# A change to a kernel

A Trainium2 kernel in raw Bass. Each change is traced through the code before it is run; then its result is given, and at the end why.

## The inputs

From the reference program:

~~~python
D_MODEL = 1024
BATCH = 1
SEQ = 512
DEPTH = 2
DEC_BATCH = 8
DEC_SEQ = 8
PAST_LEN = 4096
PAGE_SIZE = 128
N_MIXERS = 2
N_MLSTM = (DEPTH + 1) // 2
N_S5 = DEPTH // 2
M_HEADS = 8
QK_DIM = D_MODEL // 2
V_DIM = D_MODEL
DK = QK_DIM // M_HEADS
DV = V_DIM // M_HEADS
MLSTM_CHUNK = 64
IN_COLS = 2 * QK_DIM + 2 * V_DIM + 2 * M_HEADS
S5_GROUP = 16
S5_GROUPS = D_MODEL // S5_GROUP
S5_STATE = 64
DT_MIN = 0.001
DT_MAX = 0.1
D_FF = 4 * D_MODEL
EPS = 1e-6
kernel_name = "mlstm_s5_hybrid_decode_step"
~~~

The reference program's inputs, by name, type and shape:

~~~text
x_prompt: float32 [1, 512, 1024]
x_sample: float32 [8, 8, 1024]
state_mlstm_C: float32 [1, 8, 8, 64, 128]
state_mlstm_n: float32 [1, 8, 8, 64]
state_mlstm_m: float32 [1, 8, 8]
state_s5_re: float32 [1, 8, 64, 64]
state_s5_im: float32 [1, 8, 64, 64]
norm_mix_g: float32 [2, 1024]
norm_ffn_g: float32 [2, 1024]
norm_final_g: float32 [1024]
mlstm_w_in: float32 [1, 1024, 3088]
mlstm_b_i: float32 [1, 8]
mlstm_b_f: float32 [1, 8]
mlstm_head_norm_g: float32 [1, 1024]
mlstm_w_out: float32 [1, 1024, 1024]
s5_lambda_re: float32 [1, 64, 64]
s5_lambda_im: float32 [1, 64, 64]
s5_log_dt: float32 [1, 64]
s5_b_re: float32 [1, 64, 64, 16]
s5_b_im: float32 [1, 64, 64, 16]
s5_c_re: float32 [1, 64, 16, 64]
s5_c_im: float32 [1, 64, 16, 64]
s5_d: float32 [1, 1024]
s5_w_glu: float32 [1, 1024, 2048]
ffn_w_up: float32 [2, 1024, 4096]
ffn_w_down: float32 [2, 4096, 1024]
~~~

## The kernel

This version passes the check below. Parts that the changes do not touch are left out, as marked.

~~~python
from contextlib import ExitStack
import numpy as np
import concourse.bass as bass
from concourse import mybir
ALU = mybir.AluOpType
ACT = mybir.ActivationFunctionType
F32 = mybir.dt.float32
F32R = mybir.dt.float32r
P = 128
D = 1024
KT = D // P
B = 8
T = 8
TS = B * T
L = 512
N = TS + L
HN = N // 2
COLS = N // T
# ... lines 19 to 26 left out
GC = 16
SP = 64
GP = G // 2
EPS = 1e-6
PAD = (T - 1) * GC
TAPS = PAD + T * GC
# ... lines 33 to 38 left out
I_GLU = 97
# ... lines 40 to 42 left out
def build(nc, x_prompt, x_sample, st_C, st_n, st_m, st_re, st_im, g_mix, g_ffn, g_fin, w_in, b_i, b_f,
          g_head, w_out, lam_re, lam_im, log_dt, b_re, b_im, c_re, c_im, s5_d, w_glu, w_up, w_down,
          y_prompt, y_sample, p_C, p_n, p_m, p_re, p_im, s_C, s_n, s_m, s_re, s_im):
    d_taps = nc.dram_tensor("d_taps", (D, TAPS), F32, kind="Internal").ap()
    d_u = nc.dram_tensor("d_u", (D, T, COLS), F32, kind="Internal").ap()
    d_y = nc.dram_tensor("d_y", (D, T, COLS), F32, kind="Internal").ap()
# ... lines 49 to 53 left out
    ctx = ExitStack()
    with ctx:
        def sb(name, shape, dt=F32, stack=None):
            return (stack or ctx).enter_context(nc.sbuf_tensor(name, shape, dt))
# ... lines 58 to 68 left out
        s5s = sb("s5s", [P, 7, GP])
        cT = sb("cT", [P, 2, GP, GC])
# ... lines 71 to 76 left out
        A_RE, A_IM, CF_RE, CF_IM, MAG8, COS8, SIN8 = range(7)
# ... lines 78 to 81 left out
        with ExitStack() as late_taps:
            late = sb("late", [P, 2, KT, N], stack=late_taps)
# ... lines 84 to 90 left out
        with ExitStack() as mixer:
            qkvo = sb("qkvo", [P, 25, N], stack=mixer)
            with ExitStack() as lam:
# ... lines 94 to 97 left out
                craw = sb("craw", [P, 2, KT, 2, SP], stack=lam)
# ... lines 99 to 102 left out
            Kblk = sb("Kblk", [TS, 2, B, DK], stack=mixer)
# ... lines 104 to 108 left out
            MB = sb("MB", [TS, B], stack=mixer)
            st5 = sb("st5", [P, 8, 5], stack=mixer)
            Is = sb("Is", [TS, E1], stack=mixer)
        with ExitStack() as s5_mem:
            EC = sb("EC", [P, GP, SP], stack=s5_mem)
            ES = sb("ES", [P, GP, SP], stack=s5_mem)
            bb = sb("bb", [P, 2, GP, GC], stack=s5_mem)
            PW = sb("PW", [P, 3, T + 1, GP], stack=s5_mem)
            CA = sb("CA", [P, 2, GP, T + 1, GC], stack=s5_mem)
# ... lines 118 to 120 left out
            h0 = sb("h0", [P, 2, B, GP], stack=s5_mem)
            with ExitStack() as ffn_mem:
# ... lines 123 to 125 left out
                braw = sb("braw", [P, 2, GP, GC], stack=ffn_mem)
                braw_row = braw[:, 1].rearrange("p g c -> p (g c)")
                dsel = braw_row[:, 96:112]
                dterm = braw[:, 0, 0:KT, :]
                ptmp = sb("ptmp", [P, 2, N], stack=ffn_mem)
            rowsel = ptmp[:, 0, 0:11 * GC]
# ... lines 132 to 139 stand in the diff
            with ExitStack() as glu_mem:
                gbuf = sb("gbuf", [P, N], stack=glu_mem)
                sbuf = sb("sbuf", [P, N], stack=glu_mem)
                tb2 = sb("tb2", [P, N], stack=glu_mem)
                ys = sb("ys", [TS, D], stack=glu_mem)
        E = qkvo[:, 16 - KT:16, :].rearrange("p a n -> p (a n)")[:, 0:2688].rearrange("p (s n) -> p s n", s=2)
# ... lines 146 to 148 left out
            Vtok = sb("Vtok", [P, 5, H, E1], stack=att)
            Ktok = sb("Ktok", [P, 5, 4, P], stack=att)
            Cst = sb("Cst", [P, 2, 4, E1], stack=att)
        with ExitStack() as s5_a:
            U2 = sb("U2", [P, G, COLS], stack=s5_a)
# ... lines 154 to 164 stand in the diff
            ktap = sb("ktap", [P, KT, TAPS], stack=taps_mem)
        with ExitStack() as fin_mem:
            xf = sb("xf", [P, KT, N], stack=fin_mem)
            ybuf = sb("ybuf", [P, NB, D], stack=fin_mem)
        finished = [ys] + [ybuf[:, i] for i in range(NB)]
        ps = ctx.enter_context(nc.psum_tensor("ps", [P, 8, 512], F32))
# ... lines 171 to 178 left out
        def sems(names):
            return [ctx.enter_context(nc.semaphore(n)) for n in names.split()]
        (x_in, vec_in, lam_in, craw_in, nrow_in, gate_in, b_in, st5_in) = sems(
            "x_in vec_in lam_in craw_in nrow_in gate_in b_in st5_in")
        (dve_step, act_step, pool_step) = sems(
            "dve_step act_step pool_step")
        (const_done, xt_done, x_ready, vec_pe, vec_ready, lam_pe, lam_act, lam_dve, craw_pe, craw_ready) = sems(
            "const_done xt_done x_ready vec_pe vec_ready lam_pe lam_act lam_dve craw_pe craw_ready")
        (whi_done, w_ready, slab_done) = sems(
            "whi_done w_ready slab_done")
        (sq_done, sq0_done, sq7_done, acc_done, xhi_done, xg_ready, stat_done, rms_done, R_ready) = sems(
            "sq_done sq0_done sq7_done acc_done xhi_done xg_ready stat_done rms_done R_ready")
        (scaled, squared, hhi_done, hid_ready) = sems(
            "scaled squared hhi_done hid_ready")
        (gate_pe, gate_act, am_ready, q4_clear, q4_ready, m_ready, dec_rhs, tk_pe, ex_ready) = sems(
            "gate_pe gate_act am_ready q4_clear q4_ready m_ready dec_rhs tk_pe ex_ready")
        (att_const, kv_done, kv_act, kv_dve, osig_act, osig_ready, us_done, us_arg, us_exp, es_ready) = sems(
            "att_const kv_done kv_act kv_dve osig_act osig_ready us_done us_arg us_exp es_ready")
        (u_done, s_done, exp_done, p_done, p_masked) = sems(
            "u_done s_done exp_done p_done p_masked")
        (qblk_ready, ncol_ready, pv_done, ot_act, ot_ready, ssq_done, ms_ready, rstd_ready, htok_ready,
         ht_done, hf_ready) = sems(
            "qblk_ready ncol_ready pv_done ot_act ot_ready ssq_done ms_ready rstd_ready htok_ready ht_done "
            "hf_ready")
        (kws_ready, upa_done, upb_done, cb_done, c_new, n_pe, n_rows) = sems(
            "kws_ready upa_done upb_done cb_done c_new n_pe n_rows")
        (bb_done, pool_pre, taps_done, kt_act, taps_set, taps_out, h0_act) = sems(
# ... lines 206 to 220 stand in the diff
            def link(self, ins):
                self.n += 1
                ins.then_inc(self.own, 1)
                self.eng.wait_ge(self.own, self.n)
        def load_slab(sp, base, j, src):
            s = base % 2
            if base >= 2:
                sp.wait_ge(w_ready, base - 1 + 2 * j)
            sp.dma_start(raw[:, s], src).then_inc(raw_in[s], 16)
        def split_hi(act, base, j):
            s = base % 2
            if base >= 2:
                act.wait_ge(slab_done, base - 1 + 2 * j)
            act.wait_ge(raw_in[s], 16 * (base // 2 + 1) + 16 * j)
            nc.scalar.activation(whi[:, s], raw[:, s], ACT.Copy).then_inc(whi_done, 1)
        def split_lo(dve, base, j):
            s = base % 2
            dve.wait_ge(whi_done, base + 1 + 2 * j)
            nc.vector.tensor_tensor(wlo[:, s], raw[:, s], whi[:, s].bitcast(F32),
                                    ALU.subtract).then_inc(w_ready, 1)
        def product(pe, base, j, rhs, ready=None, ks=range(KT)):
            s = base % 2
            hi, lo = rhs
            if 0 in ks:
                pe.wait_ge(w_ready, base + 1 + 2 * j)
                if base >= 2:
                    pe.wait_ge(ps_free[s], base // 2 + j)
# ... lines 248 to 255 left out
            if KT - 1 in ks:
                last.then_inc(slab_done, 1)
# ... lines 258 to 267 left out
        def inv_rms(dve, n):
            dve.wait_ge(rms_done, n + 1)
            nc.vector.reciprocal(R[:], R[:]).then_inc(R_ready, 1)
# ... lines 271 to 275 left out
        X_SLABS = {1: (I_OUT, 1), 2: (I_FFN[0] + 56, 1), 3: (I_GLU + 1, 2), 4: (I_FFN[1] + 56, 1)}
        def wait_x(eng, stage, q, j=0):
            if stage == 0:
                eng.wait_ge(x_ready, q + 1)
            else:
                base, step = X_SLABS[stage]
                base += step * q
                eng.wait_ge(ps_free[base % 2], base // 2 + 1 + step * j)
# ... lines 284 to 288 left out
        def prep_lo(dve, k, n, v):
            dve.wait_ge(xhi_done, KT * n + 1 + k)
            nc.vector.scalar_tensor_tensor(tile(xg_lo, k), tile(x, k), gain(v, k), tile(xg_hi, k).bitcast(F32),
                                           ALU.mult, ALU.subtract).then_inc(xg_ready, 1)
        sq0 = (sqb[:], qkvo[:, 23])
        ACC0 = (0, 8, 16, 23, 31, 38)
        def square_sums(pool, stage):
# ... lines 296 to 299 left out
            for k in range(1, ACC0[stage + 1] - n0):
# ... lines 301 to 305 left out
                    sq = sqb[:]
                else:
                    pool.wait_ge(sq0_done, k)
                    sq = sq0[k % 2]
                nc.gpsimd.tensor_tensor(acc[:], acc[:], sq, ALU.add).then_inc(acc_done, 1)
# ... lines 311 to 317 stand in the diff
        OFF = [0, 512, 1024, 896]
        block = ctx.enter_context(nc.Block())
        @block.sync
        def _(sp):
            sp.dma_start(xtok[0:TS, 0, :], x_sample.rearrange("b t d -> (b t) d")).then_inc(x_in, 16)
# ... lines 323 to 330 left out
            with nc.allow_non_contiguous_dma(reason="80 numbers"):
                sp.dma_start(gs[:, M0:M0 + B], st_m[0].rearrange("b h -> h b")).then_inc(gate_in, 16)
                sp.dma_start(gs[:, BI:BI + 1], b_i.rearrange("a h -> h a")).then_inc(gate_in, 16)
                sp.dma_start(gs[:, BF:BF + 1], b_f.rearrange("a h -> h a")).then_inc(gate_in, 16)
            for ri, a in enumerate((c_re, c_im)):
                for dup in range(2):
                    sp.dma_start(craw[:, ri, :, dup, :],
# ... lines 338 to 347 left out
            def load_state(h):
                s = h % 2
                if h < 2:
                    sp.wait_ge(slab_done, 25)
                else:
                    sp.wait_ge(c_out[s], 16 * 3 * (h // 2))
                for b2 in range(2):
                    sp.dma_start(Cst[b2 * DK:(b2 + 1) * DK, s, :, 0:DV],
                                 st_C[0, b2::2, h].rearrange("b d e -> d b e")).then_inc(c_in[s], 16)
# ... lines 357 to 359 left out
            with nc.allow_non_contiguous_dma(reason="72 numbers"):
                sp.dma_start(s_m[0].rearrange("b h -> h b"), gs[:, MPT:MPT + B]).then_inc(out_done, 16)
                sp.dma_start(p_m[0].rearrange("b h -> h b"), gs[:, MPT + B:MPT + B + 1]).then_inc(out_done, 16)
            for h in range(H):
                s = h % 2
                sp.wait_ge(c_new, h + 1)
                for b2 in range(2):
                    sp.dma_start(s_C[0, b2::2, h].rearrange("b d e -> d b e"),
                                 Cst[b2 * DK:(b2 + 1) * DK, s, :, 0:DV]).then_inc(c_out[s], 16)
                sp.dma_start(p_C[0, 0, h], CP[:, s, :]).then_inc(c_out[s], 16)
# ... lines 370 to 399 left out
            for s in range(2):
                sp.wait_ge(c_out[s], 16 * 3 * 4)
            for ri, a in enumerate((b_re, b_im)):
                for g2 in range(2):
                    sp.dma_start(braw[g2 * SP:(g2 + 1) * SP, ri],
                                 a[0].rearrange("(a b) p c -> b p a c", b=2)[g2]).then_inc(b_in, 16)
            for hf in range(2):
                for ri, a in enumerate((st_re, st_im)):
                    sp.dma_start(srow[:, 2 * ri + hf, :],
# ... lines 409 to 415 stand in the diff
                                 d_u.rearrange("(g c) t b -> t c g b", c=GC)[T - 1 - i, :, g]).then_inc(u2_in[half], 16)
            for k in range(KT):
                if k < 6:
# ... lines 419 to 425 stand in the diff
                sp.dma_start(d_u[k * P:(k + 1) * P].rearrange("p t b -> p (t b)"), unat[:, k]).then_inc(u_out, 16)
# ... lines 427 to 445 stand in the diff
                for k in groups[n]:
                    if k >= 2:
                        sp.wait_ge(gel_done, k - 1)
                    if k == 1:
                        sp.wait_ge(r2_pe, 1)
# ... lines 451 to 458 stand in the diff
                    sp.dma_start(d_y[first * P:(last + 1) * P].rearrange("(g c) t b -> t c g b", c=GC)[i],
                                 U2[i * GC:(i + 1) * GC, 8 * first:8 * last + 8, :]).then_inc(y2_out[n % 2], 16)
                fetch_y(n)
            for i in range(2):
                load_slab(sp, I_GLU + 2 + i, 0, slab_glu[:, :, P + D * (1 - i):2 * P + D * (1 - i)])
            sp.wait_ge(ssend_rows, 1)
            for hf in range(2):
                for ri, a in enumerate((s_re, s_im)):
                    sp.dma_start(a[0].rearrange("b (a g) p -> (b a) (g p)", g=2)[hf * P:(hf + 1) * P],
                                 srow[:, 2 * ri + hf, :]).then_inc(out_done, 16)
            for ri, a in enumerate((p_re, p_im)):
                sp.dma_start(a[0, 0].rearrange("(a g) p -> a (g p)", g=2), prow[ri * GP:(ri + 1) * GP, :]).then_inc(out_done, 16)
            with sp.Fori(0, 6) as j:
                for i in range(2):
                    load_slab(sp, I_GLU + 4 + i, j, slab_glu[:, :, bass.ds(2 * P + D * (1 - i) + j * P, P)])
# ... lines 474 to 481 left out
            sp.wait_ge(c_out[0], 16 * 3 * 4)
            sp.wait_ge(c_out[1], 16 * 3 * 4)
        @block.gpsimd
        def _(pool):
# ... lines 486 to 506 left out
            own.link(nc.gpsimd.affine_select(out=MB[:], in_=MB[:], compare_op=ALU.is_ge, fill=0.0, base=0,
                                             pattern=[[-T, B]], channel_multiplier=1))
            own.link(nc.gpsimd.affine_select(out=MB[:], in_=MB[:], compare_op=ALU.is_ge, fill=0.0, base=T - 1,
                                             pattern=[[T, B]], channel_multiplier=-1))
            own.link(nc.gpsimd.tensor_copy(Msk[:].rearrange("s (b t) -> s b t", b=B),
                                           MB[:].unsqueeze(2).to_broadcast([TS, B, T])))
            nc.gpsimd.affine_select(out=Msk[:], in_=Msk[:], compare_op=ALU.is_ge, fill=0.0, base=0,
                                    pattern=[[1, TS]], channel_multiplier=-1).then_inc(att_const, 1)
            pool.wait_ge(slab_done, 25)
            nc.gpsimd.memset(Vtok[:, :, :, DV:E1], 1.0).then_inc(att_const, 1)
            pool.wait_ge(osig_act, 1)
            for h in range(H):
                nc.gpsimd.tensor_scalar(qkvo[:, 16 + h], qkvo[:, 16 + h], 1.0, 0.5, ALU.add, ALU.mult).then_inc(osig_ready, 1)
# ... lines 520 to 527 left out
            def n_column(h):
                pool.wait_ge(c_in[h % 2], 32 * (h // 2 + 1))
# ... lines 530 to 532 left out
            nc.gpsimd.tensor_tensor(es, es, Msk[:].unsqueeze(1).to_broadcast([TS, H, TS]), ALU.mult).then_inc(es_ready, 1)
# ... lines 534 to 545 left out
            def keys(h):
# ... lines 547 to 549 left out
                kc = slice(h % 2 * DK, (h % 2 + 1) * DK)
                own.link(nc.gpsimd.tensor_tensor(Kws[0:TS, s, 0, :], Ktok[0:TS, 0, h // 2, kc],
                                                 EX[0:TS, 0, h:h + 1].to_broadcast([TS, DK]), ALU.mult))
                own.link(nc.gpsimd.tensor_tensor(Kws[:, s, 1:5, :], Ktok[:, 1:5, h // 2, kc],
                                                 EX[:, 1:5, h:h + 1].to_broadcast([P, NB, DK]), ALU.mult))
                nc.gpsimd.tensor_tensor(Kblk[:, s], Kws[0:TS, s, 0, :].unsqueeze(1).to_broadcast([TS, B, DK]),
                                        MB[:].unsqueeze(2).to_broadcast([TS, B, DK]), ALU.mult).then_inc(kws_ready, 1)
# ... lines 557 to 583 left out
            for s in range(2):
                pool.wait_ge(c_out[s], 16 * 3 * 4)
# ... lines 586 to 625 left out
            pool.wait_ge(slab_done, I_FFN[0] + 56)
# ... lines 627 to 633 left out
            def gains(k):
# ... lines 635 to 640 left out
                if k:
                    pool.wait_ge(gs_ready, k)
                if k >= 2:
                    pool.wait_ge(gt_done, k - 1)
# ... lines 645 to 649 left out
                t(im, im, tmp, ALU.add).then_inc(gs_ready, 1)
# ... lines 651 to 654 left out
            nc.gpsimd.tensor_tensor(own_tap, own_tap, dterm, ALU.add).then_inc(taps_set, 1)
            gains(1)
            own.link(nc.gpsimd.memset(rowsel, 0.0))
            nc.gpsimd.memset(rowsel[:, 7 * GC:8 * GC], 1.0).then_inc(row_sel, 1)
# ... lines 659 to 661 left out
            nc.gpsimd.memset(rho[:], 0.0).then_inc(s5_set, 1)
            for k in range(2, KT):
                gains(k)
            pool.wait_ge(h_ready, KT)
            pool.wait_ge(gt_done, KT)
            pool.wait_ge(gs_ready, KT)
# ... lines 668 to 680 left out
        def _(act):
# ... lines 682 to 720 left out
            nc.scalar.activation(gs[:, DEC:DEC + B], gs[:, DEC:DEC + B], ACT.Exp).then_inc(gate_act, 1)
# ... lines 722 to 732 left out
            nc.scalar.activation(dcy[DK:P], ps[DK:P, 6, 0:64].rearrange("p (h b c) -> p h b c", h=H, c=2)[:, :, :, 1],
                                 ACT.Copy).then_inc(ex_ready, 1)
            act.wait_ge(ps_free[0], 12)
            act.wait_ge(ps_free[1], 11)
# ... lines 737 to 739 left out
            act.wait_ge(ps_free[1], 12)
            act.wait_ge(ps_free[0], 13)
            nc.scalar.activation(qkvo[:, 22:24, :], qkvo[:, 22:24, :], ACT.Tanh, scale=0.5).then_inc(osig_act, 1)
            for i in range(0, 12, 2):
                act.wait_ge(kv_done, i + 1)
                r = 2 * (i % 4)
                if i < 4:
                    nc.scalar.activation(Ktok[:, 1:5, i, :], ps[:, r, :].rearrange("p (i c) -> p i c", i=NB), ACT.Copy)
                    nc.scalar.activation(Ktok[0:TS, 0, i, :], ps[0:TS, r + 1, 0:P], ACT.Copy).then_inc(kv_act, 1)
                else:
                    nc.scalar.activation(Vtok[:, 1:5, i - 4, 0:DV], ps[:, r, :].rearrange("p (i c) -> p i c", i=NB), ACT.Copy)
                    nc.scalar.activation(Vtok[0:TS, 0, i - 4, 0:DV], ps[0:TS, r + 1, 0:P], ACT.Copy).then_inc(kv_act, 1)
# ... lines 752 to 760 left out
            def head_hi(h):
                act.wait_ge(hf_ready, h + 1)
                nc.scalar.activation(hid_hi[:, h], qkvo[:, 16 + h], ACT.Copy).then_inc(hhi_done, 1)
# ... lines 764 to 766 left out
            for h in range(H + 1):
# ... lines 768 to 776 left out
                if h < H:
# ... lines 778 to 780 left out
                    nc.scalar.activation(OT[:, 1:4, :], ps[:, 4, 0:3 * E1].rearrange("p (i c) -> p i c", i=3), ACT.Copy)
                    nc.scalar.activation(OT[:, 4, :], ps[:, 5, 0:E1], ACT.Copy)
                    nc.scalar.activation(Is[:], ps[0:TS, 5, 2 * E1:3 * E1], ACT.Copy, scale=EX[0:TS, 0, 64 + h:65 + h]).then_inc(ot_act, 1)
# ... lines 784 to 786 left out
            nc.scalar.activation(TK[0:32, 0, :], ps[0:32, 6, 256:384], ACT.Copy)
            nc.scalar.activation(TK[0:H, 1, 0:DK], ps[0:H, 7, 0:DK], ACT.Copy).then_inc(n_rows, 1)
# ... lines 789 to 792 left out
            def up_act(base, j, e, n, first=False):
                s = base % 2
                act.wait_ge(slab_done, base + 1 + 2 * j)
                nc.scalar.activation(halves(rbuf[:]), slab_ps(s), ACT.Relu).then_inc(ps_free[s], 1)
# ... lines 797 to 803 left out
            def gains_out(k):
                s = k % 2
                act.wait_ge(gt_done, k + 1)
                if k >= 2:
                    act.wait_ge(v_done, k - 1)
                elif k == 0:
                    act.wait_ge(u_out, 16 * 4)
                nc.scalar.activation(GT[:, s].rearrange("p (r q) c -> p r (q c)", r=2), ps[:, GB[k]:GB[k] + 2, :],
                                     ACT.Copy).then_inc(gt_ready, 1)
            def ffn_act(l):
                up, down = I_FFN[l], I_FFN[l] + 8
                def tile_up(base, j, e, k, first=False):
                    up_act(base, j, e, l, first)
                    nc.scalar.activation(tile(hid_hi, k), qbuf[:], ACT.Copy).then_inc(hhi_done, 1)
# ... lines 818 to 829 left out
                if l == 0:
# ... lines 831 to 833 left out
                    nc.scalar.activation(h0[:].rearrange("p r b g -> p (r b g)"), ps[:, 4, :], ACT.Copy).then_inc(h0_act, 1)
                    for r in range(2):
                        nc.scalar.activation(ktap[:, 4 * r:4 * r + 4, PAD:TAPS], ps[:, 6 + r, :].rearrange("p (k c) -> p k c", k=4),
                                             ACT.Copy).then_inc(kt_act, 1)
# ... lines 838 to 846 left out
            for s in range(2):
                act.wait_ge(c_out[s], 16 * 3 * 4)
            ffn_act(0)
            def gelu(k):
                act.wait_ge(yn_in[k % 2], 16 * (k // 2 + 1))
# ... lines 852 to 873 stand in the diff
            with act.Fori(0, 4) as j:
                for q in range(2):
                    base = I_GLU + 2 * q
                    split_hi(act, base + 2, 2 * j)
                    act.wait_ge(slab_done, base + 1 + 4 * j)
                    act.wait_ge(ps_free[0], I_GLU // 2 + 1 + q + 2 * j)
                    nc.scalar.activation(halves(gbuf[:]), slab_ps(1), ACT.Tanh, scale=0.5).then_inc(ps_free[1], 1)
# ... lines 881 to 890 left out
            for i in range(5):
                n = TS if i == 0 else P
                act.wait_ge(yt_done, i + 1)
                nc.scalar.activation(finished[i][:, 0:512], ps[0:n, YB[i], :], ACT.Copy, scale=fin[0:n, i:i + 1]).then_inc(y_act, 1)
        @block.vector
        def _(dve):
# ... lines 897 to 900 left out
            dtb = dt2[:, 1, :].unsqueeze(2).to_broadcast([GP, 2, SP])
# ... lines 902 to 906 left out
            for r, shift in ((7, 0.0), (8, 0.25)):
                own.link(V.tensor_scalar(t6, lidt, 1.0 / (2 * np.pi), shift, ALU.mult, ALU.add))
                own.link(V.tensor_scalar(t6, t6, MAGIC, None, ALU.add))
                own.link(V.tensor_scalar(t6, t6, -MAGIC, None, ALU.add))
                own.link(V.scalar_tensor_tensor(lg[:, r, :], t6, -TWO_PI_HI, lidt, ALU.mult, ALU.add))
                own.link(V.scalar_tensor_tensor(lg[:, r, :], t6, -TWO_PI_LO, lg[:, r, :], ALU.mult, ALU.add))
            own.link(V.tensor_scalar(lg[:, 8, :], lg[:, 8, :], float(np.pi / 2), None, ALU.add))
# ... lines 914 to 928 left out
            def scale_in(base, j, t):
                s = base % 2
                dve.wait_ge(slab_done, base + 1 + 2 * j)
                V.tensor_tensor(halves(tile(qkvo, t)), slab_ps(s), halves(R[:]), ALU.mult).then_inc(ps_free[s], 1)
# ... lines 933 to 945 left out
            V.tensor_scalar(halves(gw[:, LI, :]), ps[0:8, 4:6, 0:HN], gs[:, BI:BI + 1], None, ALU.add)
            dve.wait_ge(gate_act, 1)
            own.link(V.tensor_scalar(halves(gw[:, LF, :]), ps[0:8, 6:8, 0:HN], gs[:, BF:BF + 1], 0.0, ALU.add, ALU.min))
            own.link(V.tensor_tensor(gw[:, LF, :], gw[:, LF, :], gw[:, GT1, :], ALU.subtract))
            dve.wait_ge(am_ready, 1)
            own.link(V.tensor_tensor_scan(gw[:, BC, :], gw[:, AM, :], gw[:, LF, :], 0.0, ALU.mult, ALU.add))
            first = slice(0, TS + 1, T)
            own.link(V.tensor_tensor(gw[:, GT2, 0:9], gw[:, LF, first], gs[:, M0:M0 + 9], ALU.add))
# ... lines 954 to 956 left out
            own.link(V.tensor_tensor_scan(gw[:, MM, :], gw[:, LF, :], gw[:, GT1, :], 0.0, ALU.add, ALU.max))
# ... lines 958 to 961 left out
            V.tensor_copy(gs[:, MPT:MPT + B], gw[:, MM, T - 1:TS:T])
            V.tensor_copy(gs[:, MPT + B:MPT + B + 1], gw[:, MM, N - 1:N])
            own.link(V.tensor_tensor(u, gw[:, BC, :], gw[:, MM, :], ALU.subtract))
            own.link(V.tensor_tensor(Q4[0:8, :], gw[:, LI, :], gw[:, BC, :], ALU.subtract))
            own.link(V.tensor_tensor(gw[:, GT2, 0:TS].rearrange("h (b t) -> h b t", b=B),
                                     Q4[0:8, 0:TS].rearrange("h (b t) -> h b t", b=B),
                                     u[:, T - 1:TS:T].unsqueeze(2).to_broadcast([8, B, T]), ALU.add))
            own.link(V.tensor_scalar(gw[:, GT2, TS:N], Q4[0:8, TS:N], u[:, N - 1:N], None, ALU.add))
            V.tensor_copy(Q4[32:40, :], gw[:, GT2, :])
            V.tensor_scalar(Q4[64:72, :], gw[:, MM, :], -1.0, None, ALU.mult)
            own.link(V.tensor_tensor(gw[:, GT1, 0:TS].rearrange("h (b t) -> h b t", b=B),
                                     u[:, 0:TS].rearrange("h (b t) -> h b t", b=B),
                                     gs[:, M0:M0 + B].unsqueeze(2).to_broadcast([8, B, T]), ALU.add))
            V.tensor_tensor(gs[:, DEC:DEC + B], u[:, T - 1:TS:T], gs[:, M0:M0 + B], ALU.add).then_inc(m_ready, 1)
            V.tensor_copy(Q4[96:104, 0:TS], gw[:, GT1, 0:TS]).then_inc(q4_ready, 1)
            def c_columns(ri):
                dve.wait_ge(craw_pe, ri + 1)
                for g2 in range(2):
                    hf = slice(g2 * SP, (g2 + 1) * SP)
                    last = V.tensor_copy(cT[hf, ri], ps[hf, 6:8, :].rearrange("p b (q g c) -> p (b q) g c", g=2, c=GC)[:, :, g2, :])
# ... lines 982 to 1014 left out
            V.tensor_copy(s5s[:].rearrange("p v k -> p (v k)"), ps[:, 5, 0:224]).then_inc(craw_ready, 1)
# ... lines 1016 to 1020 left out
            V.tensor_tensor(gw[:, LF, 0:64].rearrange("k (h b) -> k h b", h=H),
                            ident[0:8, 0:8].unsqueeze(2).to_broadcast([8, H, B]),
                            gs[:, DEC:DEC + B].unsqueeze(1).to_broadcast([8, H, B]), ALU.mult).then_inc(dec_rhs, 1)
# ... lines 1024 to 1038 left out
            def weights(h):
# ... lines 1040 to 1042 left out
                flat = ps[:].rearrange("p b c -> p (b c)")
# ... lines 1044 to 1046 left out
            def decayed(h, b4, new):
                c = Cst[:, h % 2, b4, :]
                return V.scalar_tensor_tensor(c, c, dcy[:, h, b4:b4 + 1], new, ALU.mult, ALU.add)
# ... lines 1050 to 1056 left out
            def states_b(h):
                dve.wait_ge(upb_done, h + 1)
                if h >= 2:
                    dve.wait_ge(c_out[h % 2], 16 * 3 * (h // 2))
# ... lines 1061 to 1070 left out
            def gated_lo(h):
                dve.wait_ge(hhi_done, h + 1)
                V.tensor_tensor(hid_lo[:, h], qkvo[:, 16 + h], hid_hi[:, h].bitcast(F32), ALU.subtract).then_inc(hid_ready, 1)
            dve.wait_ge(us_done, 1)
            V.tensor_tensor(Es.rearrange("s (h t) -> s h t", h=H), ps[0:TS, 7, :].rearrange("s (h t) -> s h t", h=H),
                            TK[0:TS, 0, 0:H].unsqueeze(2).to_broadcast([TS, H, TS]), ALU.add).then_inc(us_arg, 1)
# ... lines 1077 to 1080 left out
            def head_norm(h):
                own.link(V.scalar_tensor_tensor(st5[:, 0, :], OT[:, :, DV], -1.0, OT[:, :, DV], ALU.mult, ALU.max))
                own.link(V.tensor_tensor(st5[:, 0, :], st5[:, 0, :], EX[:, :, 32 + h], ALU.max))
                own.link(V.reciprocal(st5[:, 1, :], st5[:, 0, :]))
# ... lines 1085 to 1087 left out
                V.tensor_scalar(st5[:, 4, :], st5[:, 3, :], 1.0 / DV, EPS, ALU.mult, ALU.add).then_inc(ms_ready, 1)
            def normed(h):
                dve.wait_ge(rstd_ready, h + 1)
                own.link(V.tensor_tensor(st5[:, 7, :], st5[:, 5, :], st5[:, 1, :], ALU.mult))
                V.tensor_tensor(Htok[:], OT[:, :, 0:DV], st5[:, 7, :].unsqueeze(2).to_broadcast([P, 5, DV]),
                                ALU.mult).then_inc(htok_ready, 1)
            for h in range(H + 1):
# ... lines 1095 to 1104 left out
                if h < H:
                    dve.wait_ge(ot_act, h + 1)
                    V.tensor_tensor(OT[0:TS, 0, :], ps[0:TS, 5, E1:2 * E1], Is[:], ALU.add).then_inc(ot_ready, 1)
# ... lines 1108 to 1110 left out
            def add_down(base, j, m):
                s = base % 2
                dve.wait_ge(slab_done, base + 1 + 2 * j)
                V.tensor_tensor(halves(tile(x, m)), halves(tile(x, m)), slab_ps(s), ALU.add).then_inc(ps_free[s], 1)
# ... lines 1115 to 1119 left out
            def ffn_dve(l):
                up, down = I_FFN[l], I_FFN[l] + 8
                def tile_up(base, j, e, k, first=False):
# ... lines 1123 to 1126 left out
                    dve.wait_ge(ps_free[s], base // 2 + 1 + j)
# ... lines 1128 to 1131 left out
                    V.tensor_tensor(tile(hid_lo, k), qbuf[:], tile(hid_hi, k).bitcast(F32),
                                    ALU.subtract).then_inc(hid_ready, 1)
# ... lines 1134 to 1146 left out
                if l == 0:
                    for k in range(KT):
# ... lines 1149 to 1152 left out
                        if k == 0:
                            dve.wait_ge(slab_done, down + 48)
                        V.tensor_scalar(steps(unat[:, k]), blocks(x[:, k]), gain(V_MIX1, k), None, ALU.mult).then_inc(u_ready, 1)
                        split_lo(dve, down + 50 + k, 0)
                    return
                with dve.Fori(0, 3) as j:
                    for q in range(2):
                        add_down(down + 48 + q, j, 2 * j + q)
                        split_lo(dve, down + 50 + q, j)
                for q in range(2):
# ... lines 1163 to 1208 stand in the diff
                if i < KT:
                    states(i)
                if i + 2 < KT:
                    normalised(i + 2)
                for k in GELU_LOS.get(i, ()):
                    gelu_lo(k)
            with dve.Fori(0, 4) as j:
                for q in range(2):
                    base = I_GLU + 2 * q
                    split_lo(dve, base + 2, 2 * j)
                    dve.wait_ge(ps_free[1], base // 2 + 1 + 2 * j)
                    V.tensor_scalar(sbuf[:], gbuf[:], 1.0, 0.5, ALU.add, ALU.mult).then_inc(sig_done, 1)
                    split_lo(dve, base + 3, 2 * j)
                    dve.wait_ge(sig_done, 1 + q + 2 * j)
                    dve.wait_ge(slab_done, base + 2 + 4 * j)
# ... lines 1224 to 1226 left out
                    V.tensor_tensor(tile(x, k), tile(x, k), tb2[:], ALU.add).then_inc(ps_free[0], 1)
# ... lines 1228 to 1231 left out
            V.reciprocal(fin[0:TS, 0:1], fin[0:TS, 0:1])
            V.reciprocal(fin[:, 1:5], fin[:, 1:5]).then_inc(fin_ready, 1)
# ... lines 1234 to 1239 left out
        def _(pe):
# ... lines 1241 to 1273 left out
            def c_turn(ri):
                for k in range(KT):
                    last = nc.tensor.transpose(ps[:, 6 + k // 4, k % 4 * P:(k % 4 + 1) * P],
                                               craw[:, ri, k].rearrange("p a b -> p (a b)"), ident[:])
# ... lines 1278 to 1301 left out
            pe.wait_ge(ps_free[0], 13)
            pe.wait_ge(ps_free[1], 12)
# ... lines 1304 to 1409 left out
            def taps():
                pe.wait_ge(bb_done, 1)
                for k in range(KT):
                    for q in range(4):
                        g = 4 * k + q
                        for ri in range(2):
                            last = nc.tensor.matmul(ps[32 * q:32 * q + 32, 6 + k // 4, k % 4 * P:(k % 4 + 1) * P],
                                                    bblk[:, ri, g].rearrange("p a c -> p (a c)"),
                                                    CA[:, ri, g, 0:T, :].rearrange("p j c -> p (j c)"),
                                                    start=(ri == 0), stop=(ri == 1))
                pe.wait_ge(st5_in, 64)
                for i in range(4):
                    last = nc.tensor.transpose(ps[:, 4, i * P:(i + 1) * P], srow[:, i, :], ident[:])
                last.then_inc(taps_done, 1)
            def gains_turn(k):
# ... lines 1425 to 1432 stand in the diff
                last.then_inc(gt_done, 1)
            def ffn_pe(l):
                up, down = I_FFN[l], I_FFN[l] + 8
                product(pe, up, 0, xg, (xg_ready, KT * (1 + l)))
                stats(pe, 1 + 2 * l)
# ... lines 1438 to 1458 left out
            def block_sums(k):
                s = k % 2
                pe.wait_ge(gt_ready, k + 1)
                if k:
                    pe.wait_ge(h_ready, k)
                pe.wait_ge(un_ready, k + 1)
                for q in range(4):
                    for g2 in range(2):
                        hf = slice(g2 * SP, (g2 + 1) * SP)
                        for ri in range(2):
                            last = nc.tensor.matmul(ps[hf, 4 + ri, q * COLS:(q + 1) * COLS], GT[:, s, 4 * ri + q, hf],
                                                    U2[:, 8 * k + 2 * q + g2, :], start=True, stop=True)
                last.then_inc(v_done, 1)
# ... lines 1472 to 1481 stand in the diff
                    o = [ps[:, 6 + g2, q * COLS:(q + 1) * COLS] for g2 in range(2)]
                    for g2 in range(2):
                        nc.tensor.matmul(o[g2], taps_of[k][:, 2 * q + g2, :], U2[:, 8 * k + 2 * q + g2, :], start=True, stop=False)
                    for ri in range(2):
                        for g2 in range(2):
                            st = slice(g2 * SP, (g2 + 1) * SP)
                            last = nc.tensor.matmul(o[g2], CA[st, ri, 4 * k + q, 1:T + 1, :].rearrange("p j c -> p (j c)"),
                                                    Hst[st, s, ri, q, 0:COLS], start=False, stop=(ri == 1))
                last.then_inc(sy_done, 1)
            pe.wait_ge(ps_free[0], I_GLU // 2 + 1)
            pe.wait_ge(ps_free[1], I_GLU // 2)
# ... lines 1493 to 1495 left out
            pe.wait_ge(gt_ready, 1)
            for i in range(T):
                hf, c = slice(i // 4 * 64, i // 4 * 64 + 64), (7 - i % 4) * GC
                for a in (acc, R):
                    last = nc.tensor.matmul(ps[hf, 6, 0:COLS], rowsel[:, c:c + 64], a[:, T - 1 - i::T],
                                            start=(i % 4 == 0 and a is acc), stop=(i % 4 == 3 and a is R))
            last.then_inc(r2_pe, 1)
            gains_turn(1)
# ... lines 1504 to 1516 stand in the diff
            for ks in (range(KT - 1), (KT - 1,)):
                for i in range(2):
                    product(pe, I_GLU + i, 0, hid, (hid_ready, HID0[1] - KT), ks)
            with pe.Fori(0, 7) as j:
                for q in range(2):
                    product(pe, I_GLU + 2 + q, j, hid)
# ... lines 1523 to 1533 left out
            pe.wait_ge(ps_free[0], N_SLABS // 2 + 1)
            pe.wait_ge(ps_free[1], N_SLABS // 2)
            for i in range(5):
                cols = slice(0, TS) if i == 0 else slice(TS + (i - 1) * P, TS + i * P)
# ... lines 1538 to 1548 left out
_OUTS = [(1, L, D), (B, T, D), (1, 1, H, DK, DV), (1, 1, H, DK), (1, 1, H), (1, 1, G, SP), (1, 1, G, SP),
         (1, B, H, DK, DV), (1, B, H, DK), (1, B, H), (1, B, G, SP), (1, B, G, SP)]
# ... lines 1551 to 1564 left out
~~~

## The check

Each version is built for the chip and then run in the instruction-level simulator with its race detector on. The run must end, and the outputs must be finite and agree with the reference within bounds. A version can fail by a data race, a semaphore race, a deadlock, NaN or inf, wrong values, a read of memory that it has not written, or a refusal by the build. The simulator fills memory that was never written with NaN and refuses most reads of bytes that still belong to an earlier tile.

## Change 1, to the kernel above

~~~diff
--- before.py
+++ after.py
@@ -132,8 +132,8 @@
             with ExitStack() as s5_run:
                 GS = sb("GS", [P, 2, 4, T * GC], stack=s5_run)
                 gtmp = sb("gtmp", [P, 4, T * GC], stack=s5_run)
-                rot = sb("rot", [P, 4, 4, SP], stack=s5_run)
-                rho = sb("rho", [P, 4, SP], stack=s5_run)
+                rot = sb("rot", [P, 2, 4, SP], stack=s5_run)
+                rho = sb("rho", [P, 2, 4, SP], stack=s5_run)
                 Hst = sb("Hst", [P, 2, 2, 4, COLS + 1], stack=s5_run)
                 hP = sb("hP", [P, 2, GP], stack=s5_run)
                 R2 = sb("R2", [P, COLS], stack=s5_run)
@@ -154,11 +154,10 @@
             with ExitStack() as un_mem:
                 unat = sb("unat", [P, KT, N], stack=un_mem)
             GT = sb("GT", [P, 2, 8, P], stack=s5_a)
-            MT = sb("MT", [P, 2, 8, P], stack=s5_a)
             hN = sb("hN", [P, 2, B, GP], stack=s5_a)
         yn, yv = (sqb[:], R[:]), acc
-        taps_of = [MT[:, k % 2] for k in range(KT - 2)] + [
-            late[:, i, KT - 2:KT].rearrange("p a n -> p (a n)")[:, 0:8 * P].rearrange("p (g m) -> p g m", g=8) for i in range(2)]
+        taps_of = [late[:, k % 2, k - k % 2:k - k % 2 + 2].rearrange("p a n -> p (a n)")[:, 0:8 * P]
+                   .rearrange("p (g m) -> p g m", g=8) for k in range(KT)]
         gains_by = (GS[:], cT[:].rearrange("p r (q j) c -> p r q (j c)", q=4))
         with ExitStack() as taps_mem:
             bblk = sb("bblk", [P, 2, GP, 2, GC], stack=taps_mem)
@@ -206,15 +205,16 @@
             "bb_done pool_pre taps_done kt_act taps_set taps_out h0_act")
         (u_ready, u_out, row_sel, r2_pe, r2_act, r2_ready, un_ready) = sems(
             "u_ready u_out row_sel r2_pe r2_act r2_ready un_ready")
-        (s5_set, gs_ready, gt_done, gt_ready, v_done, h_ready, hst_ready, sy_done, yev_ready, gel_done) = sems(
-            "s5_set gs_ready gt_done gt_ready v_done h_ready hst_ready sy_done yev_ready gel_done")
+        (s5_set, gs_ready, gt_done, gt_ready, v_done, h_ready, cols_ready, hst_ready, sy_done, yev_ready, gel_done) = sems(
+            "s5_set gs_ready gt_done gt_ready v_done h_ready cols_ready hst_ready sy_done yev_ready gel_done")
         (ssend_pe, ssend_rows, sig_done, glu_done) = sems(
             "ssend_pe ssend_rows sig_done glu_done")
         (fin_pe, fin_act, fin_ready, xf_ready, yt_done, y_act, y_dve, y_out, out_done) = sems(
             "fin_pe fin_act fin_ready xf_ready yt_done y_act y_dve y_out out_done")
-        raw_in, ps_free, c_in, c_out, u2_in, mt_in, late_in, yn_in, y2_out = (
+        raw_in, ps_free, c_in, c_out, u2_in, yn_in, y2_out = (
             [ctx.enter_context(nc.semaphore(f"{n}{s}")) for s in range(2)]
-            for n in ("raw_in", "ps_free", "c_in", "c_out", "u2_in", "mt_in", "late_in", "yn_in", "y2_out"))
+            for n in ("raw_in", "ps_free", "c_in", "c_out", "u2_in", "yn_in", "y2_out"))
+        mt_in = [ctx.enter_context(nc.semaphore(f"mt_in{k}")) for k in range(KT)]
         class Steps:
             def __init__(self, eng, own):
                 self.eng, self.own, self.n = eng, own, 0
@@ -311,7 +311,9 @@
         def last_squares(dve, stage):
             wait_x(dve, stage, KT - 1)
             nc.vector.tensor_tensor(R[:], x[:, KT - 1], x[:, KT - 1], ALU.mult).then_inc(sq7_done, 1)
-        GB = (6, 2, 0, 2, 0, 2, 0, 2)
+        GB = (6, 2, 2, 2, 2, 2, 2, 2)
+        A2 = ps[:, 0].rearrange("p (r q c) -> p r q c", r=2, q=4)
+        R2P = ps[:, 1, 0:COLS]
         GELUS = {4: (0,), 5: (1,), 6: (2,), 7: (3, 4), 8: (5,), 9: (6,), 10: (7,)}
         GELU_LOS = {4: (0,), 5: (1,), 7: (2, 3, 4), 8: (5,), 9: (6,), 10: (7,)}
         YB = (0, 2, 6, 0, 2)
@@ -409,7 +411,7 @@
                                  a[0].rearrange("b (a g) p -> (b a) (g p)", g=2)[hf * P:(hf + 1) * P]).then_inc(st5_in, 16)
             ffn_loads(0)
             def load_u(half):
-                sp.wait_ge(u_out, 16 * 4 * (half + 1))
+                sp.wait_ge(u_out, 16 * (KT if half else 5))
                 g = slice(half * G // 2, (half + 1) * G // 2)
                 for i in range(T):
                     sp.dma_start(U2[i * GC:(i + 1) * GC, g, :],
@@ -419,7 +421,7 @@
                     load_slab(sp, I_FFN[0] + 58 + k, 0, slab_down[0][:, FF - 1, :, (k + 2) * P:(k + 3) * P])
                 else:
                     load_slab(sp, I_GLU + k - 6, 0, slab_glu[:, :, D * (7 - k):D * (7 - k) + P])
-                if k == 4:
+                if k == 5:
                     sp.wait_ge(taps_out, 16)
                     load_u(0)
                 sp.wait_ge(u_ready, k + 1)
@@ -427,19 +429,16 @@
                 if k == 3:
                     sp.wait_ge(taps_set, 1)
                     sp.dma_start(d_taps.rearrange("(k p) c -> p k c", p=P), ktap[:]).then_inc(taps_out, 16)
-            load_u(1)
             def load_taps(k):
-                s = k % 2
-                if 2 <= k < KT - 2:
-                    sp.wait_ge(sy_done, k - 1)
                 for i in range(T):
                     sp.dma_start(taps_of[k][i * GC:(i + 1) * GC],
-                                 d_taps[k * P:(k + 1) * P, i * GC:i * GC + P].rearrange("(g c) m -> c g m", c=GC)).then_inc(mt_in[s] if k < KT - 2 else late_in[s], 16)
+                                 d_taps[k * P:(k + 1) * P, i * GC:i * GC + P].rearrange("(g c) m -> c g m", c=GC)).then_inc(mt_in[k], 16)
+            sp.wait_ge(slab_done, I_GLU)
             load_taps(0)
             load_taps(1)
-            sp.wait_ge(slab_done, I_GLU)
-            load_taps(KT - 2)
-            load_taps(KT - 1)
+            load_u(1)
+            load_taps(2)
+            load_taps(3)
             groups = ((0, 1), (2, 3), (4,), (5,), (6,), (7,))
             def fetch_y(n):
                 sp.wait_ge(y2_out[n % 2], 16 * T * (n // 2 + 1))
@@ -451,8 +450,8 @@
                     sp.dma_start(yn[k % 2], d_y[k * P:(k + 1) * P].rearrange("p t b -> p (t b)")).then_inc(yn_in[k % 2], 16)
             for n, group in enumerate(groups):
                 for k in group:
-                    if k + 2 < KT - 2:
-                        load_taps(k + 2)
+                    if k + 4 < KT:
+                        load_taps(k + 4)
                 first, last = group[0], group[-1]
                 sp.wait_ge(yev_ready, last + 1)
                 for i in range(T):
@@ -852,22 +851,41 @@
                 act.wait_ge(hid_ready, HID0[1] - KT + k)
                 nc.scalar.activation(blocks(yv[:]), steps(yn[k % 2]), ACT.Gelu_apprx_tanh).then_inc(gel_done, 1)
                 act.wait_ge(gel_done, k + 1)
-                if k >= KT - 2:
-                    act.wait_ge(sy_done, KT)
+                act.wait_ge(sy_done, k - k % 2 + 1)
                 nc.scalar.activation(hid_hi[:, k], yv[:], ACT.Copy).then_inc(hhi_done, 1)
             act.wait_ge(r2_pe, 1)
             nc.scalar.activation(R2[:], ps[:, 6, 0:COLS], ACT.Sqrt, bias=eps[:, 0:1], scale=1.0 / D).then_inc(r2_act, 1)
+            def columns(k):
+                g, s = slice(4 * k, 4 * k + 4), k % 2
+                if k >= 2:
+                    act.wait_ge(hst_ready, k - 1)
+                    nc.scalar.activation(hP[:, :, 4 * k - 8:4 * k - 4], Hst[:, s, :, :, COLS], ACT.Copy)
+                nc.scalar.activation(rho[:, s, :, 1:SP], s5s[:, MAG8, g].unsqueeze(2).to_broadcast([P, 4, SP - 1]), ACT.Copy)
+                if k >= 2:
+                    act.wait_ge(sy_done, k - 1)
+                nc.scalar.activation(Hst[:, s, :, :, 0:B], h0[:, :, :, g].rearrange("p r b g -> p r g b"),
+                                     ACT.Copy).then_inc(cols_ready, 1)
+            act.wait_ge(s5_set, 1)
+            columns(0)
+            columns(1)
             for i in range(KT + 3):
                 if i + 1 < KT:
                     gains_out(i + 1)
                 if 0 <= i - 1 < KT:
                     k = i - 1
                     act.wait_ge(sy_done, k + 1)
+                    if k + 2 < KT:
+                        columns(k + 2)
                     nc.scalar.activation(U2[:, 8 * k:8 * k + 8, :].rearrange("p (q a) b -> p a q b", a=2),
                                          ps[:, 6:8, 0:4 * COLS].rearrange("p a (q b) -> p a q b", q=4),
                                          ACT.Copy).then_inc(yev_ready, 1)
                 for k in GELUS.get(i, ()):
                     gelu(k)
+                if i == KT:
+                    act.wait_ge(hst_ready, KT)
+                    for k in range(KT - 2, KT):
+                        last = nc.scalar.activation(hP[:, :, 4 * k:4 * k + 4], Hst[:, k % 2, :, :, COLS], ACT.Copy)
+                    last.then_inc(cols_ready, 1)
             act.wait_ge(ssend_pe, 1)
             nc.scalar.activation(srow[:].rearrange("p a b -> p (a b)"), ps[:, 4, :], ACT.Copy)
             nc.scalar.activation(prow[:], ps[0:2 * GP, 5, 0:P], ACT.Copy).then_inc(ssend_rows, 1)
@@ -1163,46 +1181,42 @@
                     add_down(down + 54 + q, 0, 6 + q)
             ffn_dve(0)
             dve.wait_ge(r2_act, 1)
-            V.reciprocal(R2[:], R2[:]).then_inc(r2_ready, 1)
+            V.reciprocal(R2P, R2[:]).then_inc(r2_ready, 1)
             dve.wait_ge(r2_ready, 1)
             def normalised(k):
                 dve.wait_ge(u2_in[k // 4], 16 * T)
                 u = U2[:, 8 * k:8 * k + 8, :]
-                V.tensor_tensor(u, u, R2[:].unsqueeze(1).to_broadcast([P, 8, COLS]), ALU.mult).then_inc(un_ready, 1)
+                V.tensor_tensor(u, u, R2P.unsqueeze(1).to_broadcast([P, 8, COLS]), ALU.mult).then_inc(un_ready, 1)
             normalised(0)
             normalised(1)
             def states(k):
                 g, s = slice(4 * k, 4 * k + 4), k % 2
-                c, sn = EC[:, g], ES[:, g]
-                vr, vi = (ps[:, 4 + ri, 0:4 * COLS].rearrange("p (q c) -> p q c", q=4)[:, :, B:COLS] for ri in range(2))
-                v0 = ps[:, 4:6, 0:4 * COLS].rearrange("p r (q c) -> p r q c", q=4)[:, :, :, 0:B]
-                V.tensor_copy(rho[:, :, 1:SP], s5s[:, MAG8, g].unsqueeze(2).to_broadcast([P, 4, SP - 1]))
+                c, sn = (e[:, g].unsqueeze(1).to_broadcast([P, 2, 4, SP]) for e in (EC, ES))
+                v = ps[:, 4:6, 0:4 * COLS].rearrange("p r (q c) -> p r q c", q=4)
+                flat = lambda ap: ap.rearrange("p q c -> p (q c)")
                 dve.wait_ge(v_done, k + 1)
-                V.tensor_tensor(rot[:, 0], vr, c, ALU.mult)
-                V.tensor_tensor(rot[:, 1], vi, sn, ALU.mult)
-                V.tensor_tensor(rot[:, 2], vi, c, ALU.mult)
-                V.tensor_tensor(rot[:, 3], vr, sn, ALU.mult)
+                if k:
+                    dve.wait_ge(hst_ready, k)
+                V.tensor_tensor(rot[:], v[:, :, :, B:COLS], c, ALU.mult)
+                V.tensor_tensor(A2, v[:, :, :, B:COLS], sn, ALU.mult)
                 if k == 0:
                     dve.wait_ge(u_out, 16 * KT)
-                own.link(V.tensor_copy(hN[:, :, :, g].rearrange("p r b g -> p r g b"), v0))
-                V.tensor_tensor(rot[:, 0], rot[:, 0], rot[:, 1], ALU.add)
-                V.tensor_tensor(rot[:, 2], rot[:, 2], rot[:, 3], ALU.subtract).then_inc(h_ready, 1)
+                V.tensor_copy(hN[:, :, :, g].rearrange("p r b g -> p r g b"), v[:, :, :, 0:B]).then_inc(h_ready, 1)
                 dve.wait_ge(h_ready, k + 1)
-                flat = lambda ap: ap.rearrange("p q c -> p (q c)")
-                V.tensor_tensor_scan(flat(rot[:, 1]), flat(rho[:]), flat(rot[:, 0]), 0.0, ALU.mult, ALU.add)
-                own.link(V.tensor_tensor_scan(flat(rot[:, 3]), flat(rho[:]), flat(rot[:, 2]), 0.0, ALU.mult, ALU.add))
-                V.tensor_tensor(rot[:, 0], rot[:, 1], c, ALU.mult)
-                V.tensor_tensor(rot[:, 2], rot[:, 3], sn, ALU.mult)
-                V.tensor_tensor(rot[:, 1], rot[:, 1], sn, ALU.mult)
-                own.link(V.tensor_tensor(rot[:, 3], rot[:, 3], c, ALU.mult))
+                V.tensor_tensor(A2[:, 1], rot[:, 0], A2[:, 1], ALU.add)
+                own.link(V.tensor_tensor(A2[:, 0], rot[:, 1], A2[:, 0], ALU.subtract))
+                dve.wait_ge(cols_ready, k + 1)
+                V.tensor_tensor_scan(flat(A2[:, 1]), flat(rho[:, s]), flat(A2[:, 1]), 0.0, ALU.mult, ALU.add)
+                own.link(V.tensor_tensor_scan(flat(A2[:, 0]), flat(rho[:, s]), flat(A2[:, 0]), 0.0, ALU.mult, ALU.add))
+                own.link(V.tensor_tensor(rot[:], A2, c, ALU.mult))
+                own.link(V.tensor_tensor(A2, A2, sn, ALU.mult))
                 if k >= 2:
                     dve.wait_ge(sy_done, k - 1)
-                V.tensor_tensor(Hst[:, s, 0, :, B + 1:], rot[:, 0], rot[:, 2], ALU.subtract)
-                V.tensor_tensor(Hst[:, s, 1, :, B + 1:], rot[:, 1], rot[:, 3], ALU.add)
-                own.link(V.tensor_copy(Hst[:, s, :, :, 0:B], h0[:, :, :, g].rearrange("p r b g -> p r g b")))
-                V.tensor_copy(hP[:, :, g], Hst[:, s, :, :, COLS]).then_inc(hst_ready, 1)
+                V.tensor_tensor(Hst[:, s, 0, :, B + 1:], rot[:, 1], A2[:, 0], ALU.subtract)
+                V.tensor_tensor(Hst[:, s, 1, :, B + 1:], rot[:, 0], A2[:, 1], ALU.add).then_inc(hst_ready, 1)
             def gelu_lo(k):
                 dve.wait_ge(hhi_done, HID0[1] - KT + 1 + k)
+                dve.wait_ge(sy_done, k - k % 2 + 2)
                 V.tensor_tensor(hid_lo[:, k], yv[:], hid_hi[:, k].bitcast(F32), ALU.subtract).then_inc(hid_ready, 1)
             dve.wait_ge(s5_set, 1)
             for i in range(KT + 3):
@@ -1425,8 +1439,8 @@
                 pe.wait_ge(gs_ready, k + 1)
                 if k == 0:
                     pe.wait_ge(kt_act, 2)
-                elif k >= 3:
-                    pe.wait_ge(gt_ready, k - 1)
+                elif k >= 2:
+                    pe.wait_ge(gt_ready, k)
                 for ri in range(2):
                     for q in range(4):
                         last = nc.tensor.transpose(ps[:, GB[k] + ri, q * P:(q + 1) * P], gains_by[k % 2][:, ri, q, :], ident[:])
@@ -1472,10 +1486,8 @@
             def answers(k):
                 s = k % 2
                 pe.wait_ge(hst_ready, k + 1)
-                if k < KT - 2:
-                    pe.wait_ge(mt_in[s], 16 * T * (k // 2 + 1))
-                else:
-                    pe.wait_ge(late_in[s], 16 * T)
+                pe.wait_ge(cols_ready, k + 1)
+                pe.wait_ge(mt_in[k], 16 * T)
                 if k:
                     pe.wait_ge(yev_ready, k)
                 for q in range(4):
@@ -1504,13 +1516,14 @@
             pe.wait_ge(h0_act, 1)
             pe.wait_ge(r2_act, 1)
             for i in range(KT + 1):
+                if i < KT:
+                    block_sums(i)
                 if 0 < i < KT - 1:
                     gains_turn(i + 1)
-                if i < KT:
-                    block_sums(i)
                 if i:
                     answers(i - 1)
             pe.wait_ge(pool_pre, 1)
+            pe.wait_ge(cols_ready, KT + 1)
             for i in range(4):
                 nc.tensor.transpose(ps[:, 4, i * P:(i + 1) * P], hN[:, i // 2].rearrange("p b g -> p (b g)")[:, i % 2 * P:(i % 2 + 1) * P], ident[:])
             nc.tensor.transpose(ps[0:2 * GP, 5, 0:P], hP[:].rearrange("p r g -> p (r g)"), ident[:]).then_inc(ssend_pe, 1)
~~~

### Trace

1. Hunks in order.
 - `rot` becomes [P,2,4,SP] (4096 to 2048 bytes). `rho` becomes [P,2,4,SP] (1024 to 2048 bytes).
 - `MT` is removed. `taps_of[k]` is now two tiles of `late`.
 - `cols_ready` is added, `mt_in` becomes eight semaphores, and `late_in` goes.
 - `GB` becomes banks 6/7 once, then 2/3. `A2` is bank 0 and `R2P` is bank 1.
 - `load_u` waits 80 or 128, and `load_u(0)` moves to k == 5. The tap loads are reordered.
 - ACT gains `columns`, and the gelu waits change.
 - DVE `states` is rewritten, and `gelu_lo` gets a wait.
 - PE: the `gains_turn` wait, the `answers` waits, the loop order and a final `cols_ready` wait change.

2. Space and overlays. The start of `rho` moves from 10240 to 8192 in `s5_run`, `Hst` from 11264 to 10240, and the total shrinks by 1024. Pool zeroes all of `rho` before `s5_set`; ACT and DVE both wait for `s5_set`. `R2` moves down 1024 bytes, perhaps onto the tail of `ptmp`, whose users are mostly left out. ACT writes `R2` only after `r2_pe`, which follows the final square sums. `hN` moves to bytes 8192..10240 of the `unat` area, and its first write still waits `u_out` 128. `GT` keeps its place.

3. Semaphores. The named groups hold about 117, the pairs now 14, plus 8: about 139.

4. Tap addresses. Two tiles of N = 576 give 1152 elements, and 1024 are used. k=0 uses `late[:,0,0:2]`, k=1 `late[:,1,0:2]`, k=7 `late[:,1,6:8]`: eight disjoint places. The definitions of `hid_hi` and `hid_lo` are left out; the old wait for tiles 6 and 7 fits `late` covering both. All loads follow `sp.wait_ge(slab_done, I_GLU)`, so slabs 0..96 have finished reading. `taps_out` was waited at k == 5. gelu(k) writes the hi tile after `sy_done` k-k%2+1 (the even answer of the pair), and `gelu_lo` after k-k%2+2 (the odd one). For k=7 these are 7 and 8, which match.

5. Each `mt_in[k]` receives exactly 8 DMAs = 128, the value PE waits for. No second load shares a semaphore.

6. `u_out`. `load_u(0)` at k == 5 follows five issued DMAs, so 80 means all of them. Rows 0..511 are tiles 0..3, covered. But ACT still has `act.wait_ge(u_out, 16 * 4)` in `gains_out(0)`, and the sync queue no longer waits for 64 before DMA 4. Can DMA 4's increments help meet it? The call site is left out. It cannot stand before the last splits begin, since `u_ready` 4 needs earlier splits. If it follows the eight splits of `down + 50 + k`, ACT has already waited for slabs 97 and 98 in `raw_in`. Sync issues those at k = 6 and 7, after its wait for 80. In that case the count 64 was reached by completed DMAs 0..4 before ACT looks, and nothing is ambiguous. A call between the splits for k = 3 and k = 6 is not covered by this argument, and the printed lines do not show one.

7. Arithmetic. rot = (vr c, vi c) and A2 = (vr sn, vi sn). A2[1] = vr c + vi sn and A2[0] = vi c - vr sn, as before. After the scans A2[1] is re and A2[0] is im. Then rot = (im c, re c) and A2 = (im sn, re sn). `Hst` re = rot[1] - A2[0] and im = rot[0] + A2[1]. Both match the old forms.

8. Operands. The Trainium skill page on PSUM says a VectorE instruction may have at most one PSUM tensor input, since a second reads as zeros. `v*sn`, `rot,A2`, `rho,A2`, `A2,c` and `u,R2P` each have one. Output is fp32. The widest pattern is [2,4,64] in three free dims, fitting the three-dimensional layout of tensor_tensor. `A2` is exactly 512 fp32, one bank.

9. Same-engine order in `states`. The first products are closed by `h_ready` on the later copy, waited at once. The two combining operations touch different halves, and `own.link` follows the second; likewise for the scans. Each of the later products has its own `own.link`. The next trip waits `hst_ready` k before rewriting `rot` and `A2`. PE overwrites banks 4/5 only after `h_ready`, which is on the last reader of `v`.

10. Banks 0 and 1. The last FFN readers are on DVE; PE waited `ps_free[0]` 49 before R2, and the chain PE, ACT `r2_act`, DVE precedes `R2P`. `gains_turn` no longer uses bank 0. The GLU product comes after `answers(7)`, which waits `hst_ready` 8, the last `A2` read. Banks 2/3: `gains_turn(2)` waits `gt_ready` 2, `gains_turn(7)` waits 7; each is the evacuation of the previous one. Closed.

11. ACT `columns`. columns(0) and (1) precede the loop. columns(2) waits `hst_ready` 1 and `sy_done` 1, so the old scan and matmul reads of slot 0 are finished. It saves hP 0:4 before DVE, held by `cols_ready` 3, rewrites slot 0. columns(7) saves 20:24, and the tail saves 24:32. Count 8+1 = 9 = `KT + 1`. `h0` was written by ACT itself; is the read-after-write fenced? The following `kt_act` increments are waited by PE in `gains_turn(0)`, whose `gt_done` 1 ACT waits in `gains_out(0)`. Yes.

12. Progress. i=0: PE block_sums(0); ACT gains_out(1) has `gt_done` 2 from the earlier turn; DVE states(0) has `cols_ready` 1. i=1: block_sums(1), gains_turn(2) needs `gt_ready` 2 and has it; answers(0) gives `sy_done` 1, then columns(2). i=6: block_sums(6), gains_turn(7), answers(5) give `sy_done` 6; columns(7) gives `cols_ready` 8, so states(7) can run once block_sums(7) is done. DVE i=7: `gelu_lo(4)` needs `sy_done` 6, already reached. ACT gelu(3) waits for gelu_lo(2), which follows states(7); this needs nothing later from ACT. ACT i=8 needs answers(7), whose `yev_ready` 7 was given before gelu(3). The tail then releases PE. Sync waits for slab 96 before its tap loads, and that slab needs no tap. No cycle.

13. Weighing. No certain fault is found. The riskiest point is ACT's unchanged wait for 64 on `u_out`; the sync wait for 80 ahead of the slab 97 load closes it if the call follows the splits. The riskiest new memory access is the `late` overlay, closed by `slab_done` 97 and the paired `sy_done` waits. The forecast is a pass, with a semaphore race as the main alternative.

Verdict before the run: it passes the check (chance of passing: 76 in 100).

### Result

The version passed the check. It also gave the right result on a Trainium2 chip.

## Why change 1 passed

A near version failed with a data race:

~~~text
PsumBankConflict: PSUM bank conflict (core 0): PE WRITE(ps) and the earlier DVE READ(ps) both use PSUM bank 7, partitions 0-31, and nothing orders them: the earlier instruction is DVE instruction #541 and engine PE is only synchronized with DVE instructions through #540.
Prior Instruction I-3375 : DVE TensorTensor wait:S[u2_in0]>=128 out=[dt.float32@U2_set+1152:[[4608, 128], [1, 576]]] in=[dt.float32@U2_set+1152:[[4608, 128], [1, 576]], dt.float32@ps_set+3872:[[4096, 128], [0, 8], [1, 72]]] op=AluOpType.mult  update:S[un_ready]++1
[cut]
~~~

From that version to this one:

~~~diff
--- before.py
+++ after.py
@@ -313,6 +313,6 @@
             nc.vector.tensor_tensor(R[:], x[:, KT - 1], x[:, KT - 1], ALU.mult).then_inc(sq7_done, 1)
         GB = (6, 2, 2, 2, 2, 2, 2, 2)
-        A2, B2 = (ps[:, b].rearrange("p (r q c) -> p r q c", r=2, q=4) for b in range(2))
-        R2P = ps[:, 7, 4 * COLS:5 * COLS]
+        A2 = ps[:, 0].rearrange("p (r q c) -> p r q c", r=2, q=4)
+        R2P = ps[:, 1, 0:COLS]
         GELUS = {4: (0,), 5: (1,), 6: (2,), 7: (3, 4), 8: (5,), 9: (6,), 10: (7,)}
         GELU_LOS = {4: (0,), 5: (1,), 7: (2, 3, 4), 8: (5,), 9: (6,), 10: (7,)}
@@ -1204,15 +1204,15 @@
                 V.tensor_copy(hN[:, :, :, g].rearrange("p r b g -> p r g b"), v[:, :, :, 0:B]).then_inc(h_ready, 1)
                 dve.wait_ge(h_ready, k + 1)
-                V.tensor_tensor(B2[:, 0], rot[:, 0], A2[:, 1], ALU.add)
-                own.link(V.tensor_tensor(B2[:, 1], rot[:, 1], A2[:, 0], ALU.subtract))
+                V.tensor_tensor(A2[:, 1], rot[:, 0], A2[:, 1], ALU.add)
+                own.link(V.tensor_tensor(A2[:, 0], rot[:, 1], A2[:, 0], ALU.subtract))
                 dve.wait_ge(cols_ready, k + 1)
-                V.tensor_tensor_scan(flat(A2[:, 0]), flat(rho[:, s]), flat(B2[:, 0]), 0.0, ALU.mult, ALU.add)
-                own.link(V.tensor_tensor_scan(flat(A2[:, 1]), flat(rho[:, s]), flat(B2[:, 1]), 0.0, ALU.mult, ALU.add))
-                V.tensor_tensor(rot[:], A2, c, ALU.mult)
-                own.link(V.tensor_tensor(B2, A2, sn, ALU.mult))
+                V.tensor_tensor_scan(flat(A2[:, 1]), flat(rho[:, s]), flat(A2[:, 1]), 0.0, ALU.mult, ALU.add)
+                own.link(V.tensor_tensor_scan(flat(A2[:, 0]), flat(rho[:, s]), flat(A2[:, 0]), 0.0, ALU.mult, ALU.add))
+                own.link(V.tensor_tensor(rot[:], A2, c, ALU.mult))
+                own.link(V.tensor_tensor(A2, A2, sn, ALU.mult))
                 if k >= 2:
                     dve.wait_ge(sy_done, k - 1)
-                V.tensor_tensor(Hst[:, s, 0, :, B + 1:], rot[:, 0], B2[:, 1], ALU.subtract)
-                V.tensor_tensor(Hst[:, s, 1, :, B + 1:], rot[:, 1], B2[:, 0], ALU.add).then_inc(hst_ready, 1)
+                V.tensor_tensor(Hst[:, s, 0, :, B + 1:], rot[:, 1], A2[:, 0], ALU.subtract)
+                V.tensor_tensor(Hst[:, s, 1, :, B + 1:], rot[:, 0], A2[:, 1], ALU.add).then_inc(hst_ready, 1)
             def gelu_lo(k):
                 dve.wait_ge(hhi_done, HID0[1] - KT + 1 + k)
~~~

`answers(k)` writes banks 6 and 7 through `ps[:, 6 + g2, ...]`, while `normalised(k)` on DVE reads the reciprocal row `R2P`. The near version kept that row at `ps[:, 7, 4 * COLS:5 * COLS]`. The message's offset 3872 is 7*512 + 288, and the output offset 1152 is 2*576, so the DVE read is `normalised(2)`. It follows `states(0)`. `answers(0)` waits for `hst_ready` 1, the end of `states(0)`, and PE has asked only for `un_ready` 1 or 2, so nothing orders PE after `normalised(2)`. The PE write is likely `answers(0)`; the message does not name it. Columns 0..287 and 288..359 are disjoint, but the skill's PSUM rule works by bank and 32-partition quadrant.

This version sets `R2P = ps[:, 1, 0:COLS]`. Bank 1 is free because `B2` is gone: the sums, scans and products run in place in `A2`, bank 0, with `own.link` between reading `A2` for `rot[:]` and overwriting it. `GB` keeps `gains_turn` in banks 2 and 3 after its first turn. The last reader, `normalised(7)`, is covered by `pe.wait_ge(un_ready, k + 1)` in `block_sums(7)`, before the GLU products.

The trace in hindsight. The forecast was right. Step 10 decided it: banks 0 and 1 stay clear of PE until the GLU products, after `hst_ready` 8. It argues that wait from the last `A2` read and never follows the `R2P` reads in `normalised`; `un_ready` 8 and DVE order cover them. Recounted and correct: 139 semaphores, 9 increments of `cols_ready`, `sy_done` 7 and 8 for k = 7, and `gt_ready` 2 and 7. Step 6 rested on the unprinted call of `gains_out(0)`, and step 4 on the unprinted layout of `hid_hi` and `hid_lo`. The passing run reports no race for either; the chip run gave the right result but does not by itself prove the ordering.

To carry over. When a DVE operand is moved into PSUM, list every later access to it and every PE write or ACT access to the same bank and quadrant, even at disjoint columns, and find what orders each pair, such as the semaphore that covers the latest read.
